# Two-layer hybrid mixer trunk with dense and mixture-of-experts feed-forward layers

A Trainium2 kernel in Tile, and a series of changes to it. Each change is traced through the code, then its result is given.

The kernel runs two `mixer` layers over 256 tokens in two tiles of 128, each joining causal-block attention, a gated linear recurrence and windowed pooling, the first followed by a dense feed-forward and the second by a top-2 routed layer of eight experts. The projection, feed-forward and expert weights are loaded by `nc.sync` into `raw` tiles and split by ScalarE and VectorE into `hi` and `lo` float32r halves, which TensorE multiplies in three products summed in PSUM. The experts run in a software-pipelined loop over 48 steps, and an `If` repeats them for tokens beyond the first 128 of an expert. Pools with fixed slot counts hold all buffers, and the framework derives the semaphores and the slot waits from the tile accesses.

## The inputs

The reference program's inputs, by name, type and shape:

~~~text
x: float32 [1, 256, 1024]
w_in: float32 [2, 1024, 2304]
w_out: float32 [2, 1024, 1024]
attn_lambda: float32 [2, 4, 64]
attn_subln_g: float32 [2, 128]
pool_w: float32 [2, 4, 64, 64]
pool_scale: float32 [2, 256]
conv_w: float32 [2, 4, 256]
conv_b: float32 [2, 256]
lru_wa: float32 [2, 4, 64, 64]
lru_ba: float32 [2, 256]
lru_wi: float32 [2, 4, 64, 64]
lru_bi: float32 [2, 256]
lru_lambda: float32 [2, 256]
ln1_g: float32 [2, 1024]
ln1_b: float32 [2, 1024]
ln2_g: float32 [2, 1024]
ln2_b: float32 [2, 1024]
ffn_w_gate: float32 [1, 1024, 2816]
ffn_w_up: float32 [1, 1024, 2816]
ffn_w_down: float32 [1, 2816, 1024]
router_w: float32 [1, 1024, 8]
moe_w_gate: float32 [1, 8, 1024, 2816]
moe_w_up: float32 [1, 8, 1024, 2816]
moe_w_down: float32 [1, 8, 2816, 1024]
~~~

## The kernel

This version passes the check below.

~~~python
import math
from contextlib import ExitStack
import concourse.bass as bass
from concourse import mybir
from concourse._compat import with_exitstack
from concourse.masks import make_identity
F32 = mybir.dt.float32
F32R = mybir.dt.float32r
I32 = mybir.dt.int32
AF = mybir.ActivationFunctionType
ALU = mybir.AluOpType
AX = mybir.AxisListType
PSUM = bass.MemoryType.PSUM
P = 128
T = 256
NT = T // P
D = 1024
KD = D // P
DEPTH = 2
HEADS = 4
HD = 64
ATT = 512
LRU_C = 8.0
DFF = 2816
NE = 8
LN_EPS = 1e-5
HEAD_EPS = 1e-5
ALPHA = (2.0 * DEPTH) ** 0.25
NEG = -1.0e30
FC = 512
RAW_BUFS = 8
MORE_BUFS = 4
SPLIT_BUFS = 5
def bcast_rows(ap, offset, n):
    return bass.AP(tensor=ap.tensor, offset=ap.offset + offset, ap=[[0, P], [1, n]])
@with_exitstack
def trunk(ctx, tc, x, w_in, w_out, col_params, row_params, block_params,
          ln1_g, ln1_b, ln2_g, ln2_b, ffn_w_gate, ffn_w_up, ffn_w_down,
          router_w, moe_w_gate, moe_w_up, moe_w_down, out):
    nc = tc.nc
    vec, act, gp, pe = nc.vector, nc.scalar, nc.gpsimd, nc.tensor
    const = ctx.enter_context(tc.tile_pool(name="const", bufs=1))
    rawp = ctx.enter_context(tc.tile_pool(name="rawp", bufs=RAW_BUFS))
    hip = ctx.enter_context(tc.tile_pool(name="hip", bufs=SPLIT_BUFS))
    lop = ctx.enter_context(tc.tile_pool(name="lop", bufs=SPLIT_BUFS))
    dense = ctx.enter_context(ExitStack())
    mid = dense.enter_context(tc.tile_pool(name="mid", bufs=1))
    accp = dense.enter_context(tc.tile_pool(name="accp", bufs=4, space=PSUM))
    mmp = dense.enter_context(tc.tile_pool(name="mmp", bufs=3, space=PSUM))
    tpp = dense.enter_context(tc.tile_pool(name="tpp", bufs=1, space=PSUM))
    rings = [rawp] * RAW_BUFS
    taken = [0]
    def raw_tile(shape):
        pool = rings[taken[0] % len(rings)]
        taken[0] += 1
        raw = pool.tile(shape, F32, tag="raw", name="raw")
        return raw
    def weight(src, halves=False):
        _, na, nb = src.shape
        raw = raw_tile([P, na, nb])
        for s in (slice(0, na // 2), slice(na // 2, na)) if halves else (slice(0, na),):
            nc.sync.dma_start(raw[:, s, :], src[:, s, :])
        parts = []
        for a0 in range(0, na, na // 2):
            s = slice(a0, a0 + na // 2)
            hi = hip.tile([P, na // 2, nb], F32R, tag="hi", name="hi")
            act.copy(hi, raw[:, s, :])
            lo = lop.tile([P, na // 2, nb], F32R, tag="lo", name="lo")
            vec.tensor_sub(lo, raw[:, s, :], hi.bitcast(F32))
            parts += [(hi[:, i, :], lo[:, i, :]) for i in range(na // 2)]
        return parts
    def part(w, s):
        return w[0][:, s], w[1][:, s]
    def cols(w, c0, n):
        return w[:, c0:c0 + n].rearrange("(k p) n -> p k n", p=P)
    def rows(w, k0, n):
        return w[k0 * P:(k0 + n) * P, :].rearrange("(k p) n -> p k n", p=P)
    def split_to(hi, lo, src):
        act.copy(hi, src)
        vec.tensor_sub(lo, src, hi.bitcast(F32))
    def mm3(ps, lhs, rhs, first, last):
        (lh, ll), (rh, rl) = lhs, rhs
        pe.matmul(ps, lh, rh, start=first, stop=False)
        pe.matmul(ps, ll, rh, start=False, stop=False)
        pe.matmul(ps, lh, rl, start=False, stop=last)
    x_nat = const.tile([P, NT, D], F32, tag="x_nat", name="x_nat")
    ident = const.tile([P, P], F32, tag="ident", name="ident")
    make_identity(nc, ident)
    NPAR = 36
    base = {nm: 16 + 4 * i for i, nm in enumerate(("conv_b", "ba", "bi", "lam", "psc"))}
    par = mid.tile([P, NPAR], F32, tag="par", name="par")
    negl = mid.tile([P, DEPTH], F32, tag="negl", name="negl")
    clam = mid.tile([P, 4], F32, tag="clam", name="clam")
    gsub = mid.tile([P, DEPTH, P], F32, tag="gsub", name="gsub")
    rt_raw = const.tile([P, KD, NE], F32, tag="rt_raw", name="rt_raw")
    cnt = mid.tile([P, 2, T], F32, tag="cnt", name="cnt")
    bd = mid.tile([P, 3, DEPTH, 2, P], F32, tag="bd", name="bd")
    def pcol(nm, l, h):
        c = base[nm] + 2 * l + h
        return par[:, c:c + 1]
    def conv_col(l, j, h):
        c = (l * 4 + j) * 2 + h
        return par[:, c:c + 1]
    expo = const.tile([P, 8], F32, tag="expo", name="expo")
    gp.memset(expo, -0.5)
    def rsqrt(dst, src, scale, eps, n):
        gp.tensor_scalar(dst, src, float(scale), float(eps), op0=ALU.mult, op1=ALU.add)
        gp.tensor_tensor(dst, dst, expo[:, :n], op=ALU.pow)
    def layer_norm(ln, xs, dst, g_t, b_t, t):
        st = ln.tile([P, 2, 6], F32, tag="st", name="st", bufs=2)
        for n in range(2):
            vec.bn_stats(st[:, n, :], xs[:, n * 512:(n + 1) * 512])
        mv = ln.tile([P, 2], F32, tag="mv", name="mv", bufs=2)
        vec.bn_aggr(mv, st.rearrange("p a b -> p (a b)"))
        rs = ln.tile([P, 1], F32, tag="rs", name="rs", bufs=2)
        rsqrt(rs, mv[:, 1:2], 1.0, LN_EPS, 1)
        for n in range(2):
            s = slice(n * 512, (n + 1) * 512)
            vec.scalar_tensor_tensor(dst[:, s], xs[:, s], mv[:, 0:1], g_t[:, s], op0=ALU.subtract, op1=ALU.mult)
            vec.scalar_tensor_tensor(dst[:, s], dst[:, s], rs, b_t[:, s], op0=ALU.mult, op1=ALU.add)
    def transposed_split(tpp, src, hi, lo, t):
        for h in range(2):
            tp = tpp.tile([P, 4, P], F32, tag="tp", name="tp")
            for k in range(4):
                pe.transpose(tp[:, k, :], src[:, (4 * h + k) * P:(4 * h + k + 1) * P], ident)
            s = (slice(None), slice(4 * h, 4 * h + 4), slice(t * P, (t + 1) * P))
            split_to(hi[s], lo[s], tp)
    def gb(g, b, l):
        g_b = raw_tile([P, 2, D])
        nc.sync.dma_start(g_b[:, 0, :], bcast_rows(g, l * D, D))
        nc.sync.dma_start(g_b[:, 1, :], bcast_rows(b, l * D, D))
        return g_b[:, 0, :], g_b[:, 1, :]
    def new_xT():
        return (mid.tile([P, KD, T], F32R, tag="xh", name="xh"), mid.tile([P, KD, T], F32R, tag="xl", name="xl"))
    def project(src, c0):
        w = weight(cols(src, c0, 256))
        ps = mmp.tile([P, 2, T], F32, tag="mm", name="mm")
        for c in range(2):
            s = slice(c * P, (c + 1) * P)
            for k in range(KD):
                mm3(ps[:, c, :], part(w[k], s), (xT[0][:, k, :], xT[1][:, k, :]), k == 0, k == KD - 1)
        return ps
    def project_rows(ps, w, t):
        tok = slice(t * P, (t + 1) * P)
        for k in range(KD):
            mm3(ps, (xT[0][:, k, tok], xT[1][:, k, tok]), w[k], k == 0, k == KD - 1)
    def tmp(i, shape, name):
        tile = mid.tile(shape, F32, tag="t%d" % i, name=name)
        return tile
    few = mid.tile([P, 16], F32, tag="few", name="few")
    gp.iota(few, pattern=[[1, 16]], base=1, channel_multiplier=0, allow_small_or_imprecise_dtypes=True)
    vec.reciprocal(few, few)
    for g, w in enumerate((2, 4, 8, 16)):
        s = slice((g % 2) * 64, (g % 2) * 64 + 64)
        gp.memset(cnt[s, g // 2, :], 1.0 / w)
        gp.tensor_copy(cnt[s, g // 2, 0:w], few[s, 0:w])
    par_rows = mid.tile([NPAR, P], F32, tag="t2", name="par_rows")
    lv = mid.tile([P, DEPTH, 2, 2, HD], F32, tag="pT", name="lv")
    gp.memset(bd, 0.0)
    gp.dma_start(par_rows, col_params)
    def load_params():
        for j in range(2):
            s = slice(j * 64, (j + 1) * 64)
            nc.sync.dma_start(bd[s, :, :, :, s].rearrange("c n l h d -> c (n l h) d"),
                              block_params.rearrange("n l (h j) c d -> j c (n l h) d", j=2)[j])
        n = DEPTH * 4 * HD
        nc.sync.dma_start(lv.rearrange("p l a b d -> p (l a b d)"), bcast_rows(row_params, 0, n))
        nc.sync.dma_start(gsub.rearrange("p l d -> p (l d)"), bcast_rows(row_params, n, DEPTH * P))
        nc.sync.dma_start(rt_raw, router_w.rearrange("o (k p) e -> p (o k) e", p=P))
    def params():
        tp = tpp.tile([P, 4, P], F32, tag="tp", name="tp")
        pe.transpose(tp[:, 0, 0:NPAR], par_rows, ident[0:NPAR, 0:NPAR])
        vec.tensor_copy(par, tp[:, 0, 0:NPAR])
        lamc = par[:, base["lam"]:base["lam"] + 4]
        sp = {k: mid.tile([P, 4], F32, tag="sp" + k, name="sp" + k) for k in "atsqp"}
        act.activation(sp["a"], lamc, AF.Abs)
        act.activation(sp["t"], sp["a"], AF.Exp, scale=-1.0)
        vec.tensor_scalar_add(sp["s"], sp["t"], 2.0)
        vec.reciprocal(sp["s"], sp["s"])
        vec.tensor_mul(sp["s"], sp["s"], sp["t"])
        vec.tensor_mul(sp["q"], sp["s"], sp["s"])
        vec.tensor_scalar_mul(sp["p"], sp["q"], 1.0 / 17)
        for n in (15, 13, 11, 9, 7, 5, 3):
            vec.scalar_tensor_tensor(sp["p"], sp["p"], 1.0 / n, sp["q"], op0=ALU.add, op1=ALU.mult)
        vec.scalar_tensor_tensor(sp["p"], sp["p"], 1.0, sp["s"], op0=ALU.add, op1=ALU.mult)
        vec.tensor_scalar(sp["t"], lamc, -1.0, 0.0, op0=ALU.mult, op1=ALU.max)
        vec.scalar_tensor_tensor(sp["p"], sp["p"], 2.0, sp["t"], op0=ALU.mult, op1=ALU.add)
        vec.tensor_scalar_mul(clam, sp["p"], -LRU_C)
    def row_forms():
        lvp = mid.tile([P, DEPTH, 2, HD], F32, tag="lvp", name="lvp")
        vec.tensor_mul(lvp, lv[:, :, :, 0, :], lv[:, :, :, 1, :])
        lvs = mid.tile([P, DEPTH, 2], F32, tag="lvs", name="lvs")
        vec.reduce_sum(lvs, lvp, axis=AX.X)
        lve = mid.tile([P, DEPTH, 2], F32, tag="lve", name="lve")
        act.activation(lve, lvs, AF.Exp)
        for l in range(DEPTH):
            lam_init = 0.8 - 0.6 * math.exp(-0.3 * l)
            vec.scalar_tensor_tensor(negl[:, l:l + 1], lve[:, l, 1:2], -lam_init, lve[:, l, 0:1],
                                     op0=ALU.add, op1=ALU.subtract)
            vec.tensor_scalar_mul(gsub[:, l, :], gsub[:, l, :], 1.0 - lam_init)
    def acc_banks():
        return [[accp.tile([P, 512], F32, tag="acc", name="acc") for n in range(2)] for t in range(NT)]
    def rows_times(pa, t, lhs, w, first, last):
        tok = slice(t * P, (t + 1) * P)
        for n in range(2):
            s = slice(n * 512, (n + 1) * 512)
            for k in range(2):
                mm3(pa[t][n], (lhs[0][:, k, tok], lhs[1][:, k, tok]), part(w[k], s), first and k == 0, last and k == 1)
    def residual_norm(pa, g_t, b_t, xs, t):
        for n in range(2):
            s = slice(n * 512, (n + 1) * 512)
            vec.scalar_tensor_tensor(xs[:, t, s], x_nat[:, t, s], ALPHA, pa[t][n], op0=ALU.mult, op1=ALU.add)
        layer_norm(const, xs[:, t, :], x_nat[:, t, :], g_t, b_t, t)
    def mixer(l, mixT, then):
        v = mid.tile([P, NT, ATT], F32, tag="v", name="v")
        if l == 0:
            nc.sync.dma_start(x_nat[:, 0, :], x[0:P, :])
        w = [weight(cols(w_in[l], 2 * ATT, 256), l == 0)]
        if l == 0:
            nc.sync.dma_start(x_nat[:, 1, :], x[P:2 * P, :])
            for t in range(NT):
                transposed_split(tpp, x_nat[:, t, :], xT[0], xT[1], t)
        w += [weight(cols(w_in[l], 2 * ATT + 256, 256))]
        for t in range(NT):
            ps = mmp.tile([P, 2, 256], F32, tag="mm", name="mm")
            for c in range(2):
                project_rows(ps[:, c, :], w[c], t)
            act.copy(v[:, t, :], ps.rearrange("p a b -> p (a b)"))
            if l == 0 and t == 0:
                params()
        ps = project(w_in[l], 1792)
        xr = tmp(0, [P, 2, 3 + T], "xr")
        gp.memset(xr[:, :, 0:3], 0.0)
        act.copy(xr[:, :, 3:], ps)
        qT = mid.tile([P, HEADS, T], F32, tag="qT", name="qT")
        kT = mid.tile([P, HEADS, T], F32, tag="kT", name="kT")
        def qk(dst, c0, c):
            act.copy(dst[:, 2 * c:2 * c + 2, :], project(w_in[l], c0 + 256 * c))
        qk(qT, 0, 0)
        if l == 0:
            load_params()
        qk(kT, ATT, 0)
        if l == 0:
            row_forms()
        xc = tmp(1, [P, 2, T], "xc")
        for h in range(2):
            vec.tensor_scalar(xc[:, h, :], xr[:, h, 0:T], conv_col(l, 0, h), pcol("conv_b", l, h),
                              op0=ALU.mult, op1=ALU.add)
            for j in range(1, 4):
                vec.scalar_tensor_tensor(xc[:, h, :], xr[:, h, j:j + T], conv_col(l, j, h), xc[:, h, :],
                                         op0=ALU.mult, op1=ALU.add)
        gates = {}
        for n, nm, b in ((1, "wa", "ba"), (2, "wi", "bi")):
            pg = mmp.tile([P, 2, T], F32, tag="mm", name="mm")
            for h in range(2):
                pe.matmul(pg[:, h, :], bd[:, n, l, h, :], xc[:, h, :], start=True, stop=True)
            gt = tmp(n + 1, [P, 2, T], "gate_" + nm)
            for h in range(2):
                act.activation(gt[:, h, :], pg[:, h, :], AF.Sigmoid, bias=pcol(b, l, h))
            gates[nm] = gt
        av = tmp(4, [P, 2, T], "av")
        th = tmp(0, [P, 2, T], "th")
        for h in range(2):
            c_ = clam[:, 2 * l + h:2 * l + h + 1]
            act.activation(av[:, h, :], gates["wa"][:, h, :], AF.Exp, scale=c_)
            act.activation(th[:, h, :], gates["wa"][:, h, :], AF.Tanh, scale=c_)
        a2 = tmp(5, [P, 2, T], "a2")
        vec.tensor_mul(a2, av, av)
        vec.scalar_tensor_tensor(a2, a2, 1.0, th, op0=ALU.add, op1=ALU.mult)
        act.activation(a2, a2, AF.Sqrt, scale=-1.0)
        vec.tensor_mul(gates["wi"], gates["wi"], xc)
        vec.tensor_mul(a2, a2, gates["wi"])
        hs = tmp(2, [P, 2, T], "hs")
        for h in range(2):
            vec.tensor_tensor_scan(hs[:, h, :], av[:, h, :], a2[:, h, :], 0.0, op0=ALU.mult, op1=ALU.add)
        ps = project(w_in[l], 2048)
        xg = tmp(0, [P, 2, T], "xg")
        act.copy(xg, ps)
        gl = tmp(1, [P, 2, T], "gl")
        vec.tensor_mul(gl, xg, xg)
        vec.tensor_scalar(gl, gl, 0.044715, 1.0, op0=ALU.mult, op1=ALU.add)
        vec.tensor_mul(gl, gl, xg)
        act.activation(gl, gl, AF.Tanh, scale=math.sqrt(2.0 / math.pi))
        vec.scalar_tensor_tensor(gl, gl, 1.0, xg, op0=ALU.add, op1=ALU.mult)
        vec.scalar_tensor_tensor(gl, gl, 0.5, hs, op0=ALU.mult, op1=ALU.mult)
        split_to(mixT[0][:, 6:8, :], mixT[1][:, 6:8, :], gl)
        qk(qT, 0, 1)
        qk(kT, ATT, 1)
        probs = []
        for b in range(NT):
            ke = (b + 1) * P
            hpb = 512 // ke
            tok = slice(b * P, (b + 1) * P)
            sc = []
            for h0 in range(0, HEADS, hpb):
                for m in range(2):
                    pt = mmp.tile([P, hpb, ke], F32, tag="mm", name="sc")
                    r = slice(m * HD, (m + 1) * HD)
                    for j in range(hpb):
                        pe.matmul(pt[:, j, :], qT[r, h0 + j, tok], kT[r, h0 + j, 0:ke], start=True, stop=True)
                    sc.append((h0, m, pt))
            nm = mid.tile([P, 2, HEADS], F32, tag="nm", name="nm")
            rs = mid.tile([P, 2, HEADS], F32, tag="rs%d" % b, name="rs_")
            pr = mid.tile([P, 2, HEADS, ke], F32, tag="pr%d" % b, name="pr")
            for h0, m, pt in sc:
                hs_ = slice(h0, h0 + hpb)
                vec.memset(pt[0:64, :, ke - 64:ke], NEG)
                vec.tensor_reduce(nm[:, m, hs_], pt, axis=AX.X, op=ALU.max)
                vec.tensor_scalar_mul(nm[:, m, hs_], nm[:, m, hs_], -(HD ** -0.5))
                for j in range(hpb):
                    act.activation(pr[:, m, h0 + j, :], pt[:, j, :], AF.Exp, bias=nm[:, m, h0 + j:h0 + j + 1],
                                   scale=HD ** -0.5, accum_out=rs[:, m, h0 + j:h0 + j + 1])
            ratio = mid.tile([P, HEADS], F32, tag="ratio", name="ratio")
            vec.reciprocal(ratio, rs[:, 1, :])
            vec.scalar_tensor_tensor(ratio, ratio, negl[:, l:l + 1], rs[:, 0, :], op0=ALU.mult, op1=ALU.mult)
            vec.reciprocal(rs[:, 0, :], rs[:, 0, :])
            for h in range(HEADS):
                vec.scalar_tensor_tensor(pr[:, 0, h, :], pr[:, 1, h, :], ratio[:, h:h + 1], pr[:, 0, h, :],
                                         op0=ALU.mult, op1=ALU.add)
            probs.append((pr, rs))
        ps = project(w_in[l], 1536)
        PAD = 16
        L = PAD + T
        up = tmp(6, [P, 2, L], "up")
        gp.memset(up[:, :, 0:PAD], 0.0)
        act.copy(up[:, :, PAD:], ps)
        s2 = tmp(0, [P, 2, L], "s2")
        s4 = tmp(1, [P, 2, L], "s4")
        s8 = tmp(3, [P, L], "s8")
        s16 = tmp(4, [P, L], "s16")
        vec.tensor_add(s2[:, :, 1:L], up[:, :, 1:L], up[:, :, 0:L - 1])
        vec.tensor_add(s4[:, :, 3:L], s2[:, :, 3:L], s2[:, :, 1:L - 2])
        vec.tensor_add(s8[:, 7:L], s4[:, 1, 7:L], s4[:, 1, 3:L - 4])
        vec.tensor_add(s16[:, 15:L], s8[:, 15:L], s8[:, 7:L - 8])
        pm = tmp(5, [P, 2, T], "pm")
        vec.tensor_mul(pm[0:64, 0, :], s2[0:64, 0, PAD:], cnt[0:64, 0, :])
        vec.tensor_mul(pm[64:, 0, :], s4[64:, 0, PAD:], cnt[64:, 0, :])
        vec.tensor_mul(pm[0:64, 1, :], s8[0:64, PAD:], cnt[0:64, 1, :])
        vec.tensor_mul(pm[64:, 1, :], s16[64:, PAD:], cnt[64:, 1, :])
        vec.tensor_sub(pm, pm, up[:, :, PAD:])
        def values(b):
            pr, rs = probs[b]
            pT = mid.tile([P, NT, HEADS, P], F32, tag="pT", name="pT")
            for kt in range(b + 1):
                tp = tpp.tile([P, HEADS, P], F32, tag="tp", name="tp")
                for h in range(HEADS):
                    pe.transpose(tp[:, h, :], pr[:, 0, h, kt * P:(kt + 1) * P], ident)
                act.copy(pT[:, kt, :, :], tp)
            po = mmp.tile([P, HEADS, P], F32, tag="mm", name="mm")
            for h in range(HEADS):
                for kt in range(b + 1):
                    pe.matmul(po[:, h, :], pT[:, kt, h, :], v[:, kt, h * P:(h + 1) * P], start=(kt == 0), stop=(kt == b))
            yo = tmp(b, [P, HEADS, P], "yo")
            sq = tmp(2, [P, P], "sq")
            ms = mid.tile([P, HEADS], F32, tag="ms%d" % b, name="ms")
            for h in range(HEADS):
                act.activation(sq, po[:, h, :], AF.Square, scale=rs[:, 0, h:h + 1], accum_out=ms[:, h:h + 1])
            rr = mid.tile([P, HEADS], F32, tag="rr%d" % b, name="rr")
            rsqrt(rr, ms, 1.0 / (2 * HD), HEAD_EPS, HEADS)
            vec.tensor_mul(rr, rr, rs[:, 0, :])
            for h in range(HEADS):
                vec.scalar_tensor_tensor(yo[:, h, :], po[:, h, :], rr[:, h:h + 1], gsub[:, l, :],
                                         op0=ALU.mult, op1=ALU.mult)
            return yo
        def turn_heads(b, yo):
            tok = slice(b * P, (b + 1) * P)
            tp = tpp.tile([P, HEADS, P], F32, tag="tp", name="tp")
            for h in range(HEADS):
                pe.transpose(tp[:, h, :], yo[:, h, :], ident)
            split_to(mixT[0][:, 0:4, tok], mixT[1][:, 0:4, tok], tp)
        def pool_linear():
            pg = mmp.tile([P, 2, T], F32, tag="mm", name="mm")
            for h in range(2):
                pe.matmul(pg[:, h, :], bd[:, 0, l, h, :], pm[:, h, :], start=True, stop=True)
            for h in range(2):
                act.activation(mixT[0][:, 4 + h, :], pg[:, h, :], AF.Copy, scale=pcol("psc", l, h))
                vec.scalar_tensor_tensor(mixT[1][:, 4 + h, :], pg[:, h, :], pcol("psc", l, h),
                                         mixT[0][:, 4 + h, :].bitcast(F32), op0=ALU.mult, op1=ALU.subtract)
        pa = acc_banks()
        lhs = lambda k0: [m[:, k0:k0 + 2, :] for m in mixT]
        yo0 = values(0)
        w = weight(rows(w_out[l], 6, 2))
        for t in range(NT):
            rows_times(pa, t, lhs(6), w, True, False)
        yo1 = values(1)
        turn_heads(0, yo0)
        pool_linear()
        g_t, b_t = gb(ln1_g, ln1_b, l)
        xs = mid.tile([P, NT, D], F32, tag="pr1", name="xs")
        blocks = (0, 2, 4)
        ws = [weight(rows(w_out[l], k0, 2)) for k0 in blocks]
        for t in range(NT):
            for k0, w in zip(blocks, ws):
                rows_times(pa, t, lhs(k0), w, False, k0 == blocks[-1])
                if t == 0 and k0 == 2:
                    turn_heads(1, yo1)
            residual_norm(pa, g_t, b_t, xs, t)
            then(t)
    def dense_ffn(then):
        NCH = DFF // 256
        hTs = {}
        def hT_tile(j):
            ht = mid.tile([P, 2, 2, T], F32R, tag=("qT", "kT", "v", "pT")[j % 4], name="hT")
            hTs[j] = (ht[:, 0, :, :], ht[:, 1, :, :])
            return hTs[j]
        def up_part(j):
            pg = project(ffn_w_gate[0], 256 * j)
            sg = tmp(j % 2, [P, 2, T], "sg")
            act.activation(sg, pg, AF.Silu)
            pu = project(ffn_w_up[0], 256 * j)
            vec.tensor_mul(sg, pu, sg)
            split_to(*hT_tile(j), sg)
        def rows_part():
            piece = lambda i: (ffn_w_gate, ffn_w_up)[i % 2][0]
            ws = [weight(cols(piece(i), 256 * (i // 2), 256)) for i in range(3)]
            ps = {}
            for t in range(NT):
                for j in range(2):
                    ps[t, j] = mmp.tile([P, 2, 256], F32, tag="mm", name="mm")
                for i in range(3):
                    project_rows(ps[t, i // 2][:, i % 2, :], ws[i], t)
                rows_h(t, 0, ps[t, 0])
            w = weight(cols(piece(3), 256, 256))
            for t in range(NT):
                project_rows(ps[t, 1][:, 1, :], w, t)
                rows_h(t, 1, ps[t, 1])
        def rows_h(t, j, ps):
            hT = hT_tile(j) if t == 0 else hTs[j]
            sg = tmp(2 + 2 * j + t, [P, 2, P], "sg")
            act.activation(sg, ps[:, 0, :].rearrange("p (a b) -> p a b", a=2), AF.Silu)
            vec.tensor_mul(sg, ps[:, 1, :].rearrange("p (a b) -> p a b", a=2), sg)
            tp = tpp.tile([P, 2, P], F32, tag="tp", name="tp")
            for k in range(2):
                pe.transpose(tp[:, k, :], sg[:, k, :], ident)
            tok = slice(t * P, (t + 1) * P)
            split_to(hT[0][:, :, tok], hT[1][:, :, tok], tp)
        rows_part()
        pa = acc_banks()
        for j in range(2, NCH):
            up_part(j)
            if j < NCH - 1:
                w = weight(rows(ffn_w_down[0], 2 * (j - 2), 2))
                for t in range(NT):
                    rows_times(pa, t, hTs[j - 2], w, j == 2, False)
        g_t, b_t = gb(ln2_g, ln2_b, 0)
        xs = mid.tile([P, NT, D], F32, tag="pr1", name="xs")
        js = range(NCH - 3, NCH)
        ws = [weight(rows(ffn_w_down[0], 2 * j, 2)) for j in js]
        for t in range(NT):
            for j, w in zip(js, ws):
                rows_times(pa, t, hTs[j], w, False, j == NCH - 1)
            residual_norm(pa, g_t, b_t, xs, t)
            then(t)
    def mix_tile():
        return (mid.tile([P, KD, T], F32R, tag="mixh", name="mixh"), mid.tile([P, KD, T], F32R, tag="mixl", name="mixl"))
    xT = new_xT()
    mixT = mix_tile()
    xT_next = []
    def turn_next(t):
        if t == 0:
            xT_next.extend(new_xT())
        transposed_split(tpp, x_nat[:, t, :], *xT_next, t)
    mixer(0, mixT, turn_next)
    xT, xT_next = tuple(xT_next), []
    dense_ffn(turn_next)
    xT = tuple(xT_next)
    mixT = mix_tile()
    R = lambda nm, shape, dt=F32: mid.tile(shape, dt, tag="r_" + nm, name="r_" + nm)
    ltri = R("ltri", [P, NE, NE])
    gp.memset(ltri, 1.0)
    gp.affine_select(ltri, ltri, pattern=[[1, NE], [-1, NE]], compare_op=ALU.is_gt, fill=0.0, base=0, channel_multiplier=0)
    before = R("before", [P, P])
    gp.memset(before, 1.0)
    gp.affine_select(before, before, pattern=[[1, P]], compare_op=ALU.is_gt, fill=0.0, base=0, channel_multiplier=-1)
    ones = R("ones", [P, P])
    gp.memset(ones, 1.0)
    lg = R("lg", [P, NT, NE])
    sel = R("sel", [P, NT, NE])
    place = const.tile([P, NT, NE], F32, tag="place", name="place")
    pp = []
    def route(t):
        xr_ = mid.tile([P, KD, P], F32, tag=("xh", "xl")[t], name="xr_")
        for h in range(2):
            tp = tpp.tile([P, 4, P], F32, tag="tp", name="tp")
            for k in range(4):
                pe.transpose(tp[:, k, :], x_nat[:, t, (4 * h + k) * P:(4 * h + k + 1) * P], ident)
            act.copy(xr_[:, 4 * h:4 * h + 4, :], tp)
        pl = mmp.tile([P, NE], F32, tag="mm", name="mm")
        for k in range(KD):
            pe.matmul(pl, xr_[:, k, :], rt_raw[:, k, :], start=(k == 0), stop=(k == KD - 1))
        vec.tensor_copy(lg[:, t, :], pl)
        le = lg[:, t, :, None].to_broadcast([P, NE, NE])
        lj = lg[:, t, None, :].to_broadcast([P, NE, NE])
        c1 = R("c1", [P, NE, NE])
        c2 = R("c2", [P, NE, NE])
        rank = R("rank", [P, NE])
        vec.tensor_tensor(c1, lj, le, op=ALU.is_gt)
        vec.tensor_tensor(c2, lj, le, op=ALU.is_equal)
        vec.tensor_mul(c2, c2, ltri)
        vec.tensor_add(c1, c1, c2)
        vec.reduce_sum(rank, c1, axis=AX.X)
        vec.tensor_scalar(sel[:, t, :], rank, 2.0, None, op0=ALU.is_lt)
        p_ = mmp.tile([P, NE], F32, tag="mm", name="mm")
        if t > 0:
            pe.matmul(p_, ones, sel[:, 0, :], start=True, stop=False)
        pe.matmul(p_, before, sel[:, t, :], start=(t == 0), stop=True)
        vec.scalar_tensor_tensor(place[:, t, :], p_, 1.0, sel[:, t, :], op0=ALU.add, op1=ALU.mult)
    mixer(1, mixT, route)
    pc = mmp.tile([P, NE], F32, tag="mm", name="mm")
    for t in range(NT):
        pe.matmul(pc, ones, sel[:, t, :], start=(t == 0), stop=(t == NT - 1))
    count = const.tile([P, NE + 1], I32, tag="count", name="count")
    vec.tensor_copy(count[:, 0:NE], pc)
    cmax = R("cmax", [P, 1])
    vec.tensor_reduce(cmax, pc, axis=AX.X, op=ALU.max)
    vec.tensor_copy(count[:, NE:NE + 1], cmax)
    gate = const.tile([P, NT, NE], F32, tag="gate", name="gate")
    nmx = R("nmx", [P, NT])
    vec.tensor_reduce(nmx, lg, axis=AX.X, op=ALU.max, negate=True)
    for t in range(NT):
        act.activation(gate[:, t, :], lg[:, t, :], AF.Exp, bias=nmx[:, t:t + 1])
    vec.tensor_mul(gate, gate, sel)
    den = R("den", [P, NT])
    vec.reduce_sum(den, gate, axis=AX.X)
    vec.reciprocal(den, den)
    vec.tensor_mul(gate, gate, den[:, :, None].to_broadcast([P, NT, NE]))
    dense.close()
    moe = ctx.enter_context(ExitStack())
    psA = moe.enter_context(tc.tile_pool(name="psA", bufs=4, space=PSUM))
    psB = moe.enter_context(tc.tile_pool(name="psB", bufs=2, space=PSUM))
    psC = moe.enter_context(tc.tile_pool(name="psC", bufs=1, space=PSUM))
    psD = moe.enter_context(tc.tile_pool(name="psD", bufs=1, space=PSUM))
    more = moe.enter_context(tc.tile_pool(name="more", bufs=MORE_BUFS))
    rings += [more] * MORE_BUFS
    taken[0] = 0
    mo = moe.enter_context(tc.tile_pool(name="mo", bufs=1))
    slots = mo.tile([P, P], F32, tag="slots", name="slots")
    gp.iota(slots, pattern=[[1, P]], base=1, channel_multiplier=0, allow_small_or_imprecise_dtypes=True)
    xn = (mo.tile([P, NT, D], F32R, tag="xnh", name="xnh"), mo.tile([P, NT, D], F32R, tag="xnl", name="xnl"))
    for t in range(NT):
        split_to(xn[0][:, t, :], xn[1][:, t, :], x_nat[:, t, :])
    acc = x_nat
    act.activation(acc, x_nat, AF.Copy, scale=ALPHA)
    def places(place_cols):
        O = mo.tile([P, NT, 2, P], F32R, tag="O", name="O", bufs=2)
        OT = mo.tile([P, 2, NT, P], F32R, tag="OT", name="OT", bufs=2)
        tp = psC.tile([P, 2, NT, P], F32, tag="tp", name="tp")
        for j in range(2):
            for t in range(NT):
                vec.tensor_scalar(O[:, t, j, :], slots, place_cols[:, t, j:j + 1], None, op0=ALU.is_equal)
                pe.transpose(tp[:, j, t, :], O[:, t, j, :].bitcast(F32), ident)
        act.copy(OT, tp)
        return O, OT
    def gather(O):
        xg = (mo.tile([P, KD, 2, P], F32R, tag="xgh", name="xgh"), mo.tile([P, KD, 2, P], F32R, tag="xgl", name="xgl"))
        for k in range(0, KD, 2):
            for i in range(2):
                ps = psD.tile([P, 2, 2, P], F32, tag="sg", name="ps_g")
                for j in range(2):
                    for t in range(NT):
                        pe.matmul(ps[:, j, :, :], xn[i][:, t, (k + j) * P:(k + j + 1) * P], O[:, t, :, :],
                                  start=(t == 0), stop=(t == NT - 1))
                act.copy(xg[i][:, k:k + 2, :, :], ps)
        return xg
    chunks = [(f, min(FC, DFF - f)) for f in range(0, DFF, FC)]
    def expert_weights(e):
        return [w[0][bass.ds(e, 1), :, :].rearrange("e a b -> (e a) b") for w in (moe_w_gate, moe_w_up, moe_w_down)]
    def up_part(ws, xg, j, f, n, between=None):
        pg = psA.tile([P, FC], F32, tag="gu", name="pg")
        pu = psA.tile([P, FC], F32, tag="gu", name="pu")
        kn = 2048 // n
        for k0 in range(0, KD, kn):
            if k0 + kn == KD and between is not None:
                between()
            for ps, w_ in ((pg, ws[0]), (pu, ws[1])):
                w = weight(cols(w_[k0 * P:(k0 + kn) * P, :], f, n))
                for h in range(0, kn, kn // 2):
                    ks = range(h, h + kn // 2)
                    for k in ks:
                        for i in range(2):
                            pe.matmul(ps[:, :n], xg[i][:, k0 + k, j, :], w[k][0], start=(k0 + k + i == 0), stop=False)
                    for k in ks:
                        pe.matmul(ps[:, :n], xg[0][:, k0 + k, j, :], w[k][1], start=False, stop=(k0 + k == KD - 1))
        return pg, pu
    def glu(pg, pu, n):
        sg = mo.tile([P, FC], F32, tag="sg", name="sg", bufs=2)
        act.activation(sg[:, :n], pg[:, :n], AF.Silu)
        vec.tensor_mul(sg[:, :n], pu[:, :n], sg[:, :n])
        return sg
    def turn(f, n, hh):
        nk = n // P
        tp = psC.tile([P, 4, P], F32, tag="tp", name="tp_h")
        for k in range(nk):
            pe.transpose(tp[:, k, :], hh[:, k * P:(k + 1) * P], ident)
        hT = (mo.tile([P, 4, P], F32R, tag="hTh", name="hTh", bufs=2),
              mo.tile([P, 4, P], F32R, tag="hTl", name="hTl", bufs=2))
        split_to(hT[0][:, :nk, :], hT[1][:, :nk, :], tp[:, :nk, :])
        return hT
    def down_part(ws, py, f, n, hT):
        nk = n // P
        for k0 in range(0, nk, 2):
            w = weight(rows(ws[2], f // P + k0, 2))
            for k in range(2):
                first, last = f + k0 + k == 0, f + (k0 + k + 1) * P == DFF
                halves = [(py[nn], slice(nn * 512, (nn + 1) * 512)) for nn in range(2)]
                for i in range(2):
                    for ps, s in halves:
                        pe.matmul(ps, hT[i][:, k0 + k, :], w[k][0][:, s], start=(first and i == 0), stop=False)
                for ps, s in halves:
                    pe.matmul(ps, hT[0][:, k0 + k, :], w[k][1][:, s], start=False, stop=last)
    def y_banks():
        return [psB.tile([P, 512], F32, tag="y", name="py") for n in range(2)]
    def combine(onehot, gate_cols, py):
        yh = mo.tile([P, D], F32R, tag="yh", name="yh")
        yl = mo.tile([P, D], F32R, tag="yl", name="yl")
        for n in range(2):
            s = slice(n * 512, (n + 1) * 512)
            split_to(yh[:, s], yl[:, s], py[n])
        for t in range(NT):
            for n in range(2):
                s = slice(n * 512, (n + 1) * 512)
                ps = psD.tile([P, 512], F32, tag="sg", name="ps_c")
                pe.matmul(ps, onehot[:, t, :], yh[:, s], start=True, stop=False)
                pe.matmul(ps, onehot[:, t, :], yl[:, s], start=False, stop=True)
                vec.scalar_tensor_tensor(acc[:, t, s], ps, gate_cols[:, t, :], acc[:, t, s], op0=ALU.mult, op1=ALU.add)
    pairs = {}
    def pair(e):
        if e % 2 == 0 and e < NE:
            O, OT = places(place[:, :, e:e + 2])
            pairs[e // 2] = gather(O), OT
    pair(0)
    steps = [(e, f, n) for e in range(NE) for f, n in chunks]
    prev = None
    turned = []
    for step in steps + [None]:
        now = prev
        between = lambda: turned.append(turn(*now[1:]))
        if step is not None:
            e, f, n = step
            pgu = up_part(expert_weights(e), pairs[e // 2][0], e % 2, f, n, between if now else None)
            if f + n == DFF:
                pair(e + 1)
        else:
            between()
        if now is not None:
            e1, f1, n1, _ = now
            if f1 == 0:
                py = y_banks()
            down_part(expert_weights(e1), py, f1, n1, turned.pop())
            if f1 + n1 == DFF:
                combine(pairs[e1 // 2][1][:, e1 % 2, :, :], gate[:, :, e1:e1 + 1], py)
        if step is not None:
            prev = (e, f, n, glu(*pgu, n))
    most = nc.values_load(count[0:1, NE:NE + 1], min_val=0, max_val=T)
    with tc.If(most > P):
        vec.tensor_scalar_add(slots, slots, float(P))
        with tc.For_i(0, NE, 1) as e:
            pg_e = mo.tile([P, 2, NT, 2], F32, tag="pg_e", name="pg_e")
            for j in range(2):
                vec.tensor_copy(pg_e[:, 0, :, j:j + 1], place[:, :, bass.ds(e, 1)])
                vec.tensor_copy(pg_e[:, 1, :, j:j + 1], gate[:, :, bass.ds(e, 1)])
            O, OT = places(pg_e[:, 0, :, :])
            xg = gather(O)
            ws = expert_weights(e)
            py = y_banks()
            for f, n in chunks:
                down_part(ws, py, f, n, turn(f, n, glu(*up_part(ws, xg, 0, f, n), n)))
            combine(OT[:, 0, :, :], pg_e[:, 1, :, 0:1], py)
    g_t, b_t = gb(ln2_g, ln2_b, 1)
    for t in range(NT):
        layer_norm(const, acc[:, t, :], acc[:, t, :], g_t, b_t, t)
        nc.sync.dma_start(out[t * P:(t + 1) * P, :], acc[:, t, :])
_INS = ['x', 'w_in', 'w_out', 'col_params', 'row_params', 'block_params', 'ln1_g', 'ln1_b', 'ln2_g', 'ln2_b',
        'ffn_w_gate', 'ffn_w_up', 'ffn_w_down', 'router_w', 'moe_w_gate', 'moe_w_up', 'moe_w_down']
def kernel(**inputs):
    import numpy as _np
    import concourse.bacc as _bacc
    import concourse.tile as _tile
    from concourse.bass_utils import run_bass_kernel_spmd as _run
    nc = _bacc.Bacc("TRN2", target_bir_lowering=False, num_devices=1)
    inputs = {k: _np.asarray(v) for k, v in inputs.items()}
    inputs['col_params'] = _np.concatenate([inputs[k].reshape(-1, P) for k in (
        'conv_w', 'conv_b', 'lru_ba', 'lru_bi', 'lru_lambda', 'pool_scale')])
    inputs['row_params'] = _np.concatenate([inputs[k].reshape(-1) for k in ('attn_lambda', 'attn_subln_g')])
    inputs['block_params'] = _np.stack([inputs[k] for k in ('pool_w', 'lru_wa', 'lru_wi')])
    arrays, args = {}, []
    for name in _INS:
        a = _np.ascontiguousarray(inputs[name])
        arrays[f"in_{name}_dram"] = a
        h = nc.dram_tensor(f"in_{name}_dram", a.shape, mybir.dt.from_np(a.dtype), kind="ExternalInput").ap()
        args.append(h.rearrange("b s d -> (b s) d") if name == 'x' else h)
    o = nc.dram_tensor("out_0_dram", (1, T, D), F32, kind="ExternalOutput").ap()
    args.append(o.rearrange("b s d -> (b s) d"))
    with _tile.TileContext(nc, schedule_with_timeline_sim=True) as tc:
        trunk(tc, *args)
    r = _run(nc, [arrays], core_ids=[0])
    return r.results[0]["out_0_dram"]
~~~

## The check

Each version is built for the chip and then run in the instruction-level simulator with its race detector on. The run must end, and the outputs must be finite and agree with the reference within bounds. A version can fail by a data race (a PSUM bank conflict among them), a semaphore race, a deadlock, NaN or inf, wrong values, a read of memory that it has not written, or a refusal by the build. The simulator fills memory that was never written with NaN and refuses most reads of bytes that still belong to an earlier tile. Tile gives a tile its slot at its first write; tiles of one tag take their slots in the order in which the code first writes them, while other ready work may be reordered; a deadlock over slots is found when the kernel is built.

## Change 1, to the kernel above

~~~diff
--- before.py
+++ after.py
@@ -1,5 +1,5 @@
 import math
-from contextlib import ExitStack
+from contextlib import ExitStack, nullcontext
 import concourse.bass as bass
 from concourse import mybir
 from concourse._compat import with_exitstack
@@ -28,9 +28,9 @@
 ALPHA = (2.0 * DEPTH) ** 0.25
 NEG = -1.0e30
 FC = 512
-RAW_BUFS = 8
+RAW_BUFS = 7
 MORE_BUFS = 4
-SPLIT_BUFS = 5
+SPLIT_BUFS = 6
 def bcast_rows(ap, offset, n):
     return bass.AP(tensor=ap.tensor, offset=ap.offset + offset, ap=[[0, P], [1, n]])
 @with_exitstack
@@ -78,11 +78,13 @@
     def split_to(hi, lo, src):
         act.copy(hi, src)
         vec.tensor_sub(lo, src, hi.bitcast(F32))
+    def after(instruction):
+        return tc.issue_after(instruction.ins) if instruction is not None else nullcontext()
     def mm3(ps, lhs, rhs, first, last):
         (lh, ll), (rh, rl) = lhs, rhs
         pe.matmul(ps, lh, rh, start=first, stop=False)
         pe.matmul(ps, ll, rh, start=False, stop=False)
-        pe.matmul(ps, lh, rl, start=False, stop=last)
+        return pe.matmul(ps, lh, rl, start=False, stop=last)
     x_nat = const.tile([P, NT, D], F32, tag="x_nat", name="x_nat")
     ident = const.tile([P, P], F32, tag="ident", name="ident")
     make_identity(nc, ident)
@@ -205,7 +207,8 @@
         for n in range(2):
             s = slice(n * 512, (n + 1) * 512)
             for k in range(2):
-                mm3(pa[t][n], (lhs[0][:, k, tok], lhs[1][:, k, tok]), part(w[k], s), first and k == 0, last and k == 1)
+                mm = mm3(pa[t][n], (lhs[0][:, k, tok], lhs[1][:, k, tok]), part(w[k], s), first and k == 0, last and k == 1)
+        return mm
     def residual_norm(pa, g_t, b_t, xs, t):
         for n in range(2):
             s = slice(n * 512, (n + 1) * 512)
@@ -389,9 +392,11 @@
         xs = mid.tile([P, NT, D], F32, tag="pr1", name="xs")
         blocks = (0, 2, 4)
         ws = [weight(rows(w_out[l], k0, 2)) for k0 in blocks]
+        mm = None
         for t in range(NT):
             for k0, w in zip(blocks, ws):
-                rows_times(pa, t, lhs(k0), w, False, k0 == blocks[-1])
+                with after(mm if t > 0 and k0 == blocks[0] else None):
+                    mm = rows_times(pa, t, lhs(k0), w, False, k0 == blocks[-1])
                 if t == 0 and k0 == 2:
                     turn_heads(1, yo1)
             residual_norm(pa, g_t, b_t, xs, t)
@@ -446,9 +451,11 @@
         xs = mid.tile([P, NT, D], F32, tag="pr1", name="xs")
         js = range(NCH - 3, NCH)
         ws = [weight(rows(ffn_w_down[0], 2 * j, 2)) for j in js]
+        mm = None
         for t in range(NT):
             for j, w in zip(js, ws):
-                rows_times(pa, t, hTs[j], w, False, j == NCH - 1)
+                with after(mm if t > 0 and j == js[0] else None):
+                    mm = rows_times(pa, t, hTs[j], w, False, j == NCH - 1)
             residual_norm(pa, g_t, b_t, xs, t)
             then(t)
     def mix_tile():
~~~

The change moves one buffer's space from `rawp` to `hip` and `lop`, and uses `tc.issue_after` to queue the first `rows_times` of the second token tile behind the last matmul of the first. Two things are to be checked: whether all `hi` and `lo` tiles of `ws` can hold slots until that matmul issues, and whether `rawp` with seven slots serves every `raw_tile` call, `gb` included.

`ws` makes three `weight` calls with `na` equal to 2, in `mixer` as in `dense_ffn`, so a list has six `hi` and six `lo` tiles. The last `mm3` of `t` = 0, whose third matmul is `mm`, reads the sixth pair. At `t` = 1 the matmuls on `ws[0]` are queued behind `mm`, and those on `ws[1]` and `ws[2]` follow because they add to the same `pa[1][n]`. All six pairs are live together, and `SPLIT_BUFS = 6` holds them. Tiles that had these slots before are read by earlier matmuls that carry no edge to `mm`, and later tiles of the tag come after `ws`.

`gb` holds one `raw` slot until `layer_norm` at `t` = 1, and the `ws` weights take three, four of seven. Each of the three is freed by its own `act.copy` and `vec.tensor_sub`, which need only the split slots above. Later weights are first written after these four. The last `gb` call follows the `If`, whose earlier `raw` tiles are all freed by their splits. Both places hold.

Verdict: it passes the check.

Result: the version passed the check.

## Change 2, on top of change 1

~~~diff
--- before.py
+++ after.py
@@ -28,9 +28,9 @@
 ALPHA = (2.0 * DEPTH) ** 0.25
 NEG = -1.0e30
 FC = 512
-RAW_BUFS = 7
+RAW_BUFS = 8
 MORE_BUFS = 4
-SPLIT_BUFS = 6
+SPLIT_BUFS = 5
 def bcast_rows(ap, offset, n):
     return bass.AP(tensor=ap.tensor, offset=ap.offset + offset, ap=[[0, P], [1, n]])
 @with_exitstack
~~~

The change sets `RAW_BUFS` back to 8 and `SPLIT_BUFS` back to 5, and keeps the `issue_after` edges in `mixer` and `dense_ffn`. Two things are to be checked: whether every `hi` and `lo` tile of `ws` can get a slot without a release that waits behind `mm`, and whether the pools `rawp`, `hip` and `lop` at these sizes fit in SBUF beside `mid`.

Each `ws` list is three `weight` calls of two halves, six `hi` tiles, and `hip` has five slots. `ws[0]` and `ws[1]` take four, and the first half of `ws[2]` takes the fifth. The second half is read by the last matmul of `t` = 0, which is `mm`. All five held tiles are also read at `t` = 1: the matmuls on `ws[0]` are queued behind `mm`, and those on the others add to the same `pa[1][n]` after them. So the sixth `act.copy(hi, raw[:, s, :])` waits for a release, the release waits for a `t` = 1 matmul, that matmul waits for `mm`, and `mm` waits for the sixth tile. The circle closes in `mixer(0, ...)`.

Space is unchanged: 8 × 8 + 10 × 4 = 104 KiB per partition, against 7 × 8 + 12 × 4 = 104 in the version it starts from. The jam reaches `rawp` too: `gb` and `ws[2]` keep two slots, four weights of `rows_part` and two of `up_part(2)` fill six, and the load of `ffn_w_down` finds none of eight.

Verdict: it deadlocks.

Result: the version deadlocked.

~~~text
DeadlockException: Deadlock detected!
Tile raw_1555 (needed by I-1556, InstDMACopy from kernel.py::62) is waiting for a slot of tag 'raw' (without tag= or offset=, a tile's tag is its name) of pool 'rawp' (bufs=8); all of that tag's slots are held by raw_1010, raw_1157, raw_1167, raw_1177, raw_1352, raw_1431, raw_1492, raw_986.
Tile hi_1016 (needed by I-1017, InstTensorCopy from kernel.py::67) is waiting for a slot of tag 'hi' (without tag= or offset=, a tile's tag is its name) of pool 'hip' (bufs=5); all of that tag's slots are held by hi_1002, hi_1006, hi_1012, hi_992, hi_996.
If the tiles on a line above must be live at the same time, raise bufs= for their tag or give some of them another tag.
  line 701, in kernel: with _tile.TileContext(nc, schedule_with_timeline_sim=True) as tc:
~~~

## Change 3, to the kernel above

~~~diff
--- before.py
+++ after.py
@@ -602,12 +602,9 @@
             w = weight(rows(ws[2], f // P + k0, 2))
             for k in range(2):
                 first, last = f + k0 + k == 0, f + (k0 + k + 1) * P == DFF
-                halves = [(py[nn], slice(nn * 512, (nn + 1) * 512)) for nn in range(2)]
-                for i in range(2):
-                    for ps, s in halves:
-                        pe.matmul(ps, hT[i][:, k0 + k, :], w[k][0][:, s], start=(first and i == 0), stop=False)
-                for ps, s in halves:
-                    pe.matmul(ps, hT[0][:, k0 + k, :], w[k][1][:, s], start=False, stop=last)
+                for nn in range(2):
+                    s = slice(nn * 512, (nn + 1) * 512)
+                    mm3(py[nn], (hT[0][:, k0 + k, :], hT[1][:, k0 + k, :]), part(w[k], s), first, last)
     def y_banks():
         return [psB.tile([P, 512], F32, tag="y", name="py") for n in range(2)]
     def combine(onehot, gate_cols, py):
~~~

The change replaces the operand-grouped matmul loops of `down_part` with one `mm3` call per output half, so each `py` bank receives its three products in succession. Two things are to be checked: whether each `py` bank sees `start` only on its first matmul and `stop` only on its last, and whether `mm3` pairs the `hT` and `w[k]` parts into the same three products.

`first` is `f + k0 + k == 0`, true only for the first row block of an expert, and `mm3` passes it only to its first matmul. `last` is `f + (k0 + k + 1) * P == DFF`, true only at `f` = 2560 with `k` = 1, since 2560 + 256 = 2816, and `mm3` passes it only to its third. Each `py[nn]` thus gets 22 × 3 = 66 matmuls, with one `start` and one `stop`. A `py` tile is 512 fp32, one 2 KiB bank. The Trainium skill, page "PSUM — Partial Sum Buffer", states that the starting matmul clears the bits of its own bank only, so the start of `py[1]` between two products of `py[0]` leaves `py[0]` alone.

`mm3` unpacks `hT[0]`, `hT[1]` as `lh`, `ll` and `part(w[k], s)` as the `hi` and `lo` slices `rh`, `rl`. It issues `lh`·`rh`, `ll`·`rh` and `lh`·`rl`, the same three products in the same order per bank as the removed loops. Only the interleaving of two separate banks differs, and no tile is added, so slots and sums stay as they were.

Verdict: it passes the check.

Result: the version passed the check.

## Change 4, to the kernel above

~~~diff
--- before.py
+++ after.py
@@ -691,7 +691,7 @@
         args.append(h.rearrange("b s d -> (b s) d") if name == 'x' else h)
     o = nc.dram_tensor("out_0_dram", (1, T, D), F32, kind="ExternalOutput").ap()
     args.append(o.rearrange("b s d -> (b s) d"))
-    with _tile.TileContext(nc, schedule_with_timeline_sim=True) as tc:
+    with _tile.TileContext(nc, linearize=True) as tc:
         trunk(tc, *args)
     r = _run(nc, [arrays], core_ids=[0])
     return r.results[0]["out_0_dram"]
~~~

The change builds the kernel with `linearize=True` in place of `schedule_with_timeline_sim=True`, and leaves the body of `trunk` alone. Two things are to be checked: whether in code order every `sc` tile of `mmp` gets a slot before the reads that free earlier ones, and whether in code order the `hi` and `lo` tiles of each `ws` list get slots within `SPLIT_BUFS`.

`mixer` makes the scores of a block in a loop that only writes: each `pt` is an `mmp` tile with `tag="mm"`, filled by `pe.matmul` and appended to `sc`. For `b` = 0, `ke` is 128 and `hpb` is 4, so there are two tiles. For `b` = 1, `ke` is 256 and `hpb` is 2, so `h0` in 0, 2 and `m` in 0, 1 give four. `mmp` has `bufs=3`, and the reads that free a `pt` stand in the later loop `for h0, m, pt in sc`. In code order the first three tiles take all slots. The first matmul into the fourth tile waits for a slot, the slot waits for `act.activation` on the first `pt`, and that comes after this matmul. The circle closes in `mixer(0, ...)`.

`ws` holds three `weight` results, six `hi` tiles against `SPLIT_BUFS = 5`, and every `rows_times` that reads them comes after the whole list. In code order the sixth `act.copy` has no release of the first five before it. That is a second fault, but it stands after the `probs` loop, so the scores stop first.

Verdict: it deadlocks.

Result: the version deadlocked.

~~~text
DeadlockException: Deadlock detected!
Tile sc_760 (needed by I-761, InstMatmult from kernel.py::300) is waiting for a slot of tag 'mm' of pool 'mmp' (bufs=3); all of that tag's slots are held by sc_751, sc_754, sc_757.
If the tiles on a line above must be live at the same time, raise bufs= for their tag or give some of them another tag.
  line 694, in kernel: with _tile.TileContext(nc, linearize=True) as tc:
~~~

## Change 5, on top of change 1

~~~diff
--- before.py
+++ after.py
@@ -108,10 +108,11 @@
     def rsqrt(dst, src, scale, eps, n):
         gp.tensor_scalar(dst, src, float(scale), float(eps), op0=ALU.mult, op1=ALU.add)
         gp.tensor_tensor(dst, dst, expo[:, :n], op=ALU.pow)
-    def layer_norm(ln, xs, dst, g_t, b_t, t):
-        st = ln.tile([P, 2, 6], F32, tag="st", name="st", bufs=2)
-        for n in range(2):
-            vec.bn_stats(st[:, n, :], xs[:, n * 512:(n + 1) * 512])
+    def layer_norm(ln, xs, dst, g_t, b_t, st=None):
+        if st is None:
+            st = ln.tile([P, 2, 6], F32, tag="st", name="st", bufs=2)
+            for n in range(2):
+                vec.bn_stats(st[:, n, :], xs[:, n * 512:(n + 1) * 512])
         mv = ln.tile([P, 2], F32, tag="mv", name="mv", bufs=2)
         vec.bn_aggr(mv, st.rearrange("p a b -> p (a b)"))
         rs = ln.tile([P, 1], F32, tag="rs", name="rs", bufs=2)
@@ -213,7 +214,7 @@
         for n in range(2):
             s = slice(n * 512, (n + 1) * 512)
             vec.scalar_tensor_tensor(xs[:, t, s], x_nat[:, t, s], ALPHA, pa[t][n], op0=ALU.mult, op1=ALU.add)
-        layer_norm(const, xs[:, t, :], x_nat[:, t, :], g_t, b_t, t)
+        layer_norm(const, xs[:, t, :], x_nat[:, t, :], g_t, b_t)
     def mixer(l, mixT, then):
         v = mid.tile([P, NT, ATT], F32, tag="v", name="v")
         if l == 0:
@@ -615,22 +616,39 @@
                         pe.matmul(ps, hT[i][:, k0 + k, :], w[k][0][:, s], start=(first and i == 0), stop=False)
                 for ps, s in halves:
                     pe.matmul(ps, hT[0][:, k0 + k, :], w[k][1][:, s], start=False, stop=last)
+    def last_down_part(ws, py, f, hT):
+        raw = raw_tile([P, 2, D])
+        for nn in range(2):
+            s = slice(nn * 512, (nn + 1) * 512)
+            nc.sync.dma_start(raw[:, :, s], rows(ws[2], f // P, 2)[:, :, s])
+        for nn in range(2):
+            s = slice(nn * 512, (nn + 1) * 512)
+            hi = hip.tile([P, 2, 512], F32R, tag="hi", name="hi")
+            lo = lop.tile([P, 2, 512], F32R, tag="lo", name="lo")
+            split_to(hi, lo, raw[:, :, s])
+            for k in range(2):
+                mm3(py[nn], (hT[0][:, k, :], hT[1][:, k, :]), (hi[:, k, :], lo[:, k, :]), False, k == 1)
     def y_banks():
         return [psB.tile([P, 512], F32, tag="y", name="py") for n in range(2)]
-    def combine(onehot, gate_cols, py):
+    def combine(onehot, gate_cols, py, stats=None):
         yh = mo.tile([P, D], F32R, tag="yh", name="yh")
         yl = mo.tile([P, D], F32R, tag="yl", name="yl")
-        for n in range(2):
-            s = slice(n * 512, (n + 1) * 512)
-            split_to(yh[:, s], yl[:, s], py[n])
-        for t in range(NT):
+        if stats is None:
             for n in range(2):
                 s = slice(n * 512, (n + 1) * 512)
-                ps = psD.tile([P, 512], F32, tag="sg", name="ps_c")
-                pe.matmul(ps, onehot[:, t, :], yh[:, s], start=True, stop=False)
-                pe.matmul(ps, onehot[:, t, :], yl[:, s], start=False, stop=True)
-                vec.scalar_tensor_tensor(acc[:, t, s], ps, gate_cols[:, t, :], acc[:, t, s], op0=ALU.mult, op1=ALU.add)
+                split_to(yh[:, s], yl[:, s], py[n])
+        for t, n in [(t, n) for t in range(NT) for n in range(2)] if stats is None else [(t, n) for n in range(2) for t in range(NT)]:
+            s = slice(n * 512, (n + 1) * 512)
+            if stats is not None and t == 0:
+                split_to(yh[:, s], yl[:, s], py[n])
+            ps = (psD if stats is None else psA).tile([P, 512], F32, tag="sg" if stats is None else "gu", name="ps_c")
+            pe.matmul(ps, onehot[:, t, :], yh[:, s], start=True, stop=False)
+            pe.matmul(ps, onehot[:, t, :], yl[:, s], start=False, stop=True)
+            vec.scalar_tensor_tensor(acc[:, t, s], ps, gate_cols[:, t, :], acc[:, t, s], op0=ALU.mult, op1=ALU.add)
+            if stats is not None:
+                vec.bn_stats(stats[:, t, n, :], acc[:, t, s])
     pairs = {}
+    stats = mo.tile([P, NT, 2, 6], F32, tag="stats", name="stats")
     def pair(e):
         if e % 2 == 0 and e < NE:
             O, OT = places(place[:, :, e:e + 2])
@@ -653,13 +671,18 @@
             e1, f1, n1, _ = now
             if f1 == 0:
                 py = y_banks()
-            down_part(expert_weights(e1), py, f1, n1, turned.pop())
+            if step is None:
+                last_down_part(expert_weights(e1), py, f1, turned.pop())
+                g_t, b_t = gb(ln2_g, ln2_b, 1)
+            else:
+                down_part(expert_weights(e1), py, f1, n1, turned.pop())
             if f1 + n1 == DFF:
-                combine(pairs[e1 // 2][1][:, e1 % 2, :, :], gate[:, :, e1:e1 + 1], py)
+                combine(pairs[e1 // 2][1][:, e1 % 2, :, :], gate[:, :, e1:e1 + 1], py, None if step else stats)
         if step is not None:
             prev = (e, f, n, glu(*pgu, n))
     most = nc.values_load(count[0:1, NE:NE + 1], min_val=0, max_val=T)
     with tc.If(most > P):
+        rings[:] = [rawp] * RAW_BUFS
         vec.tensor_scalar_add(slots, slots, float(P))
         with tc.For_i(0, NE, 1) as e:
             pg_e = mo.tile([P, 2, NT, 2], F32, tag="pg_e", name="pg_e")
@@ -673,10 +696,14 @@
             for f, n in chunks:
                 down_part(ws, py, f, n, turn(f, n, glu(*up_part(ws, xg, 0, f, n), n)))
             combine(OT[:, 0, :, :], pg_e[:, 1, :, 0:1], py)
-    g_t, b_t = gb(ln2_g, ln2_b, 1)
+        for t in range(NT):
+            for n in range(2):
+                vec.bn_stats(stats[:, t, n, :], acc[:, t, n * 512:(n + 1) * 512])
     for t in range(NT):
-        layer_norm(const, acc[:, t, :], acc[:, t, :], g_t, b_t, t)
-        nc.sync.dma_start(out[t * P:(t + 1) * P, :], acc[:, t, :])
+        layer_norm(const, acc[:, t, :], acc[:, t, :], g_t, b_t, stats[:, t, :, :])
+        for n in range(1 + t):
+            w = D // (1 + t)
+            (nc.sync, nc.scalar)[n].dma_start(out[t * P:(t + 1) * P, n * w:(n + 1) * w], acc[:, t, n * w:(n + 1) * w])
 _INS = ['x', 'w_in', 'w_out', 'col_params', 'row_params', 'block_params', 'ln1_g', 'ln1_b', 'ln2_g', 'ln2_b',
         'ffn_w_gate', 'ffn_w_up', 'ffn_w_down', 'router_w', 'moe_w_gate', 'moe_w_up', 'moe_w_down']
 def kernel(**inputs):
@@ -698,7 +725,7 @@
         args.append(h.rearrange("b s d -> (b s) d") if name == 'x' else h)
     o = nc.dram_tensor("out_0_dram", (1, T, D), F32, kind="ExternalOutput").ap()
     args.append(o.rearrange("b s d -> (b s) d"))
-    with _tile.TileContext(nc, schedule_with_timeline_sim=True) as tc:
+    with _tile.TileContext(nc) as tc:
         trunk(tc, *args)
     r = _run(nc, [arrays], core_ids=[0])
     return r.results[0]["out_0_dram"]
~~~

The change gives the last expert its own down projection and combine order, precomputes `stats`, loads `g_t` and `b_t` before the `If`, restricts its ring to `rawp`, splits the final store, and uses the default scheduler. Two things are to be checked: whether the `For_i` weights get `rawp` slots while the `gb` tile stays live, and whether `stats` describes the final `acc` on both paths.

The `raw_tile` calls after `taken[0] = 0` number 22 gate and up weights and 11 down weights per expert, 33 × 8 = 264 with the one in `last_down_part`. `rings` then has 7 + 4 = 11 entries, and 264 is 24 × 11, so the `gb` call gets `rings[0]`, which is `rawp`. Its `g_t` and `b_t` are read by the final `layer_norm`, after the `If`. Inside the `If`, `rings[:] = [rawp] * RAW_BUFS` sends all 33 weights of the traced `For_i` body to `rawp`, so the body uses its seven slots.

The `If` is scheduled as one unit, so it starts when those seven are free. The `gb` tile holds one and six remain. Its release waits for `layer_norm`, `layer_norm` waits for the `If`, which writes `acc` and `stats`, and the `If` waits for that slot. The circle is closed whichever scheduler is used.

`stats` itself is right: the last `combine` runs `vec.bn_stats` after each final update of `acc[:, t, s]`, and the `If` recomputes all four pieces after its loop.

Verdict: it deadlocks.

Result: the version deadlocked.

~~~text
DeadlockException: Deadlock detected!
Tile raw_11262 (needed by I-11177, BassTileConditionalBlock from kernel.py::684) is waiting for a slot of tag 'raw' (without tag= or offset=, a tile's tag is its name) of pool 'rawp' (bufs=7); only 1 of that tag's slots is held (by raw_11134), but this control-flow block can't start until as many are free as its body uses.
If the tiles on a line above must be live at the same time, raise bufs= for their tag or give some of them another tag.
  line 728, in kernel: with _tile.TileContext(nc) as tc:
~~~

## Change 6, on top of change 1

~~~diff
--- before.py
+++ after.py
@@ -50,9 +50,10 @@
     tpp = dense.enter_context(tc.tile_pool(name="tpp", bufs=1, space=PSUM))
     rings = [rawp] * RAW_BUFS
     taken = [0]
-    def raw_tile(shape):
-        pool = rings[taken[0] % len(rings)]
-        taken[0] += 1
+    def raw_tile(shape, pool=None):
+        if pool is None:
+            pool = rings[taken[0] % len(rings)]
+            taken[0] += 1
         raw = pool.tile(shape, F32, tag="raw", name="raw")
         return raw
     def weight(src, halves=False):
@@ -108,10 +109,11 @@
     def rsqrt(dst, src, scale, eps, n):
         gp.tensor_scalar(dst, src, float(scale), float(eps), op0=ALU.mult, op1=ALU.add)
         gp.tensor_tensor(dst, dst, expo[:, :n], op=ALU.pow)
-    def layer_norm(ln, xs, dst, g_t, b_t, t):
-        st = ln.tile([P, 2, 6], F32, tag="st", name="st", bufs=2)
-        for n in range(2):
-            vec.bn_stats(st[:, n, :], xs[:, n * 512:(n + 1) * 512])
+    def layer_norm(ln, xs, dst, g_t, b_t, st=None):
+        if st is None:
+            st = ln.tile([P, 2, 6], F32, tag="st", name="st", bufs=2)
+            for n in range(2):
+                vec.bn_stats(st[:, n, :], xs[:, n * 512:(n + 1) * 512])
         mv = ln.tile([P, 2], F32, tag="mv", name="mv", bufs=2)
         vec.bn_aggr(mv, st.rearrange("p a b -> p (a b)"))
         rs = ln.tile([P, 1], F32, tag="rs", name="rs", bufs=2)
@@ -213,7 +215,7 @@
         for n in range(2):
             s = slice(n * 512, (n + 1) * 512)
             vec.scalar_tensor_tensor(xs[:, t, s], x_nat[:, t, s], ALPHA, pa[t][n], op0=ALU.mult, op1=ALU.add)
-        layer_norm(const, xs[:, t, :], x_nat[:, t, :], g_t, b_t, t)
+        layer_norm(const, xs[:, t, :], x_nat[:, t, :], g_t, b_t)
     def mixer(l, mixT, then):
         v = mid.tile([P, NT, ATT], F32, tag="v", name="v")
         if l == 0:
@@ -615,22 +617,39 @@
                         pe.matmul(ps, hT[i][:, k0 + k, :], w[k][0][:, s], start=(first and i == 0), stop=False)
                 for ps, s in halves:
                     pe.matmul(ps, hT[0][:, k0 + k, :], w[k][1][:, s], start=False, stop=last)
+    def last_down_part(ws, py, f, hT):
+        raw = raw_tile([P, 2, D])
+        for nn in range(2):
+            s = slice(nn * 512, (nn + 1) * 512)
+            nc.sync.dma_start(raw[:, :, s], rows(ws[2], f // P, 2)[:, :, s])
+        for nn in range(2):
+            s = slice(nn * 512, (nn + 1) * 512)
+            hi = hip.tile([P, 2, 512], F32R, tag="hi", name="hi")
+            lo = lop.tile([P, 2, 512], F32R, tag="lo", name="lo")
+            split_to(hi, lo, raw[:, :, s])
+            for k in range(2):
+                mm3(py[nn], (hT[0][:, k, :], hT[1][:, k, :]), (hi[:, k, :], lo[:, k, :]), False, k == 1)
     def y_banks():
         return [psB.tile([P, 512], F32, tag="y", name="py") for n in range(2)]
-    def combine(onehot, gate_cols, py):
+    def combine(onehot, gate_cols, py, stats=None):
         yh = mo.tile([P, D], F32R, tag="yh", name="yh")
         yl = mo.tile([P, D], F32R, tag="yl", name="yl")
-        for n in range(2):
-            s = slice(n * 512, (n + 1) * 512)
-            split_to(yh[:, s], yl[:, s], py[n])
-        for t in range(NT):
+        if stats is None:
             for n in range(2):
                 s = slice(n * 512, (n + 1) * 512)
-                ps = psD.tile([P, 512], F32, tag="sg", name="ps_c")
-                pe.matmul(ps, onehot[:, t, :], yh[:, s], start=True, stop=False)
-                pe.matmul(ps, onehot[:, t, :], yl[:, s], start=False, stop=True)
-                vec.scalar_tensor_tensor(acc[:, t, s], ps, gate_cols[:, t, :], acc[:, t, s], op0=ALU.mult, op1=ALU.add)
+                split_to(yh[:, s], yl[:, s], py[n])
+        for t, n in [(t, n) for t in range(NT) for n in range(2)] if stats is None else [(t, n) for n in range(2) for t in range(NT)]:
+            s = slice(n * 512, (n + 1) * 512)
+            if stats is not None and t == 0:
+                split_to(yh[:, s], yl[:, s], py[n])
+            ps = (psD if stats is None else psA).tile([P, 512], F32, tag="sg" if stats is None else "gu", name="ps_c")
+            pe.matmul(ps, onehot[:, t, :], yh[:, s], start=True, stop=False)
+            pe.matmul(ps, onehot[:, t, :], yl[:, s], start=False, stop=True)
+            vec.scalar_tensor_tensor(acc[:, t, s], ps, gate_cols[:, t, :], acc[:, t, s], op0=ALU.mult, op1=ALU.add)
+            if stats is not None:
+                vec.bn_stats(stats[:, t, n, :], acc[:, t, s])
     pairs = {}
+    stats = mo.tile([P, NT, 2, 6], F32, tag="stats", name="stats")
     def pair(e):
         if e % 2 == 0 and e < NE:
             O, OT = places(place[:, :, e:e + 2])
@@ -653,13 +672,18 @@
             e1, f1, n1, _ = now
             if f1 == 0:
                 py = y_banks()
-            down_part(expert_weights(e1), py, f1, n1, turned.pop())
+            if step is None:
+                last_down_part(expert_weights(e1), py, f1, turned.pop())
+                g_t, b_t = gb(ln2_g, ln2_b, 1)
+            else:
+                down_part(expert_weights(e1), py, f1, n1, turned.pop())
             if f1 + n1 == DFF:
-                combine(pairs[e1 // 2][1][:, e1 % 2, :, :], gate[:, :, e1:e1 + 1], py)
+                combine(pairs[e1 // 2][1][:, e1 % 2, :, :], gate[:, :, e1:e1 + 1], py, None if step else stats)
         if step is not None:
             prev = (e, f, n, glu(*pgu, n))
     most = nc.values_load(count[0:1, NE:NE + 1], min_val=0, max_val=T)
     with tc.If(most > P):
+        rings[:] = [rawp] * RAW_BUFS
         vec.tensor_scalar_add(slots, slots, float(P))
         with tc.For_i(0, NE, 1) as e:
             pg_e = mo.tile([P, 2, NT, 2], F32, tag="pg_e", name="pg_e")
@@ -673,10 +697,14 @@
             for f, n in chunks:
                 down_part(ws, py, f, n, turn(f, n, glu(*up_part(ws, xg, 0, f, n), n)))
             combine(OT[:, 0, :, :], pg_e[:, 1, :, 0:1], py)
-    g_t, b_t = gb(ln2_g, ln2_b, 1)
+        for t in range(NT):
+            for n in range(2):
+                vec.bn_stats(stats[:, t, n, :], acc[:, t, n * 512:(n + 1) * 512])
     for t in range(NT):
-        layer_norm(const, acc[:, t, :], acc[:, t, :], g_t, b_t, t)
-        nc.sync.dma_start(out[t * P:(t + 1) * P, :], acc[:, t, :])
+        layer_norm(const, acc[:, t, :], acc[:, t, :], g_t, b_t, stats[:, t, :, :])
+        for n in range(1 + t):
+            w = D // (1 + t)
+            (nc.sync, nc.scalar)[n].dma_start(out[t * P:(t + 1) * P, n * w:(n + 1) * w], acc[:, t, n * w:(n + 1) * w])
 _INS = ['x', 'w_in', 'w_out', 'col_params', 'row_params', 'block_params', 'ln1_g', 'ln1_b', 'ln2_g', 'ln2_b',
         'ffn_w_gate', 'ffn_w_up', 'ffn_w_down', 'router_w', 'moe_w_gate', 'moe_w_up', 'moe_w_down']
 def kernel(**inputs):
~~~

The change adds an unused `pool` argument to `raw_tile`, reorders the last expert's down projection and combine, precomputes `stats`, loads `g_t` and `b_t` before the `If`, restricts its ring to `rawp`, and splits the final store. Two things are to be checked: whether the `gb` tile's slot leaves the `For_i` weights enough of `rawp`, and whether `stats` matches the final `acc` on both paths.

`gb` calls `raw_tile([P, 2, D])` with no `pool`, so its tile comes from `rings`. Since `taken[0] = 0`, the eight experts have made 8 × 22 calls in `up_part` and 8 × 11 for the down weights, the last in `last_down_part`: 264 in all. `rings` holds seven `rawp` and four `more`, and 264 % 11 is 0, so the tile lands in `rawp`. The only readers of `g_t` and `b_t` stand in the `layer_norm` loop below the `If`. The `If` body resets `rings` to `rawp` alone and makes 33 weights per traced trip, so it uses all seven slots.

Instructions inside the `If` do not interleave with those outside, and the block starts only with its seven slots free. One is held by `gb`, leaving six. The slot waits for `layer_norm`, `layer_norm` waits for the block's writes to `acc` and `stats`, and the block waits for the slot: a deadlock.

`stats` holds on both paths: `combine` takes `vec.bn_stats` of each half right after its last update, and the `If` takes all of them again after `For_i`.

Verdict: it deadlocks.

Result: the version deadlocked.

~~~text
DeadlockException: Deadlock detected!
Tile raw_11262 (needed by I-11177, BassTileConditionalBlock from kernel.py::685) is waiting for a slot of tag 'raw' (without tag= or offset=, a tile's tag is its name) of pool 'rawp' (bufs=7); only 1 of that tag's slots is held (by raw_11134), but this control-flow block can't start until as many are free as its body uses.
If the tiles on a line above must be live at the same time, raise bufs= for their tag or give some of them another tag.
  line 729, in kernel: with _tile.TileContext(nc, schedule_with_timeline_sim=True) as tc:
~~~
